# A change to a kernel

A Trainium2 kernel in raw Bass. Each change is traced through the code before it is run; then its result is given, and at the end why.

## The inputs

From the reference program:

~~~python
D_MODEL = 1024
BATCH = 1
SEQ = 512
DEPTH = 1
DEC_BATCH = 8
DEC_SEQ = 4
PAST_LEN = 1024
PAGE_SIZE = 128
D_MIX = D_MODEL
D_A = D_MIX // 4
G_A = 4
GD_A = D_A // G_A
CHUNK = 128
HEAD_DIM = 64
H_B = (D_MIX - D_A) // HEAD_DIM
D_B = H_B * HEAD_DIM
D_IN = 2 * D_A + 3 * D_B
DILATED = ((128, 1), (512, 4), (2048, 16))
WIN_MAX = max(w for w, _ in DILATED)
QBLK = 128
ROT_DIM = HEAD_DIM // 4
ROPE_THETA = 500000.0
PEER_HEADS = 8
N_KEYS = 128
N_EXPERTS = N_KEYS * N_KEYS
D_KEY = 256
DK_HALF = D_KEY // 2
TOPK = 16
TOK_BLK = 256
EPS = 1e-6
NEG = -1e30
kernel_name = "hybrid_gmlp_dilated_peer_step"
_drawn_inputs = setup_inputs
def setup_inputs(seed: int = 0) -> dict:
    key = jax.random.key(seed)
    ks = jax.random.split(key, 20)
    buf = min(WIN_MAX, PAST_LEN)
    f32 = jnp.float32
    nrm = lambda k, shape, sc: jax.random.normal(k, shape, f32) * sc
    return {
        "x_prompt": nrm(ks[0], (BATCH, SEQ, D_MODEL), 1.0),
        "x_sample": nrm(ks[1], (DEC_BATCH, DEC_SEQ, D_MODEL), 1.0),
        "cache_k_win": nrm(ks[2], (DEPTH, DEC_BATCH, buf, H_B, HEAD_DIM), 1.0),
        "cache_v_win": nrm(ks[3], (DEPTH, DEC_BATCH, buf, H_B, HEAD_DIM), 1.0),
        "attn_norm": 1.0 + nrm(ks[4], (DEPTH, D_MODEL), 0.02),
        "w_in": nrm(ks[5], (DEPTH, D_MODEL, D_IN), D_MODEL ** -0.5),
        "ln_v_g": 1.0 + nrm(ks[6], (DEPTH, D_A), 0.02),
        "ln_v_b": nrm(ks[7], (DEPTH, D_A), 0.02),
        "w_s": nrm(ks[8], (DEPTH, G_A, CHUNK, CHUNK), CHUNK ** -0.5),
        "b_s": 1.0 + nrm(ks[9], (DEPTH, G_A, CHUNK), 0.1),
        "w_out": nrm(ks[10], (DEPTH, D_MIX, D_MODEL), D_MIX ** -0.5),
        "ffn_norm": 1.0 + nrm(ks[11], (DEPTH, D_MODEL), 0.02),
        "peer_w_q": nrm(ks[12], (DEPTH, D_MODEL, PEER_HEADS * D_KEY), D_MODEL ** -0.5),
        "peer_sub_keys": nrm(ks[13], (DEPTH, PEER_HEADS, 2, N_KEYS, DK_HALF), DK_HALF ** -0.5),
        "peer_u": nrm(ks[14], (DEPTH, N_EXPERTS, D_MODEL), D_MODEL ** -0.5),
        "peer_v": nrm(ks[15], (DEPTH, N_EXPERTS, D_MODEL), 0.25),
        "final_norm": 1.0 + nrm(ks[16], (D_MODEL,), 0.02),
    }
def setup_inputs(seed=0):
    import zlib
    import numpy as np
    out = dict(_drawn_inputs(seed))
    spreads = {}
    factors = {'attn_norm': 2.829,
     'ln_v_g': 19.484,
     'ln_v_b': 20.205,
     'ffn_norm': 9.695,
     'final_norm': 23.367}
    for name, (base, spread) in spreads.items():
        noise = np.random.default_rng([zlib.crc32(name.encode()), seed]).standard_normal(out[name].shape)
        drawn = base * np.exp(spread * noise) if base else spread * noise
        out[name] = __import__('jax').numpy.asarray(drawn.astype(out[name].dtype))
    for name, factor in factors.items():
        out[name] = (out[name] * factor).astype(out[name].dtype)
    return out
~~~

## The kernel

This version passes the check below. Parts that the changes do not touch are left out, as marked.

~~~python
import math
from contextlib import ExitStack
import numpy as np
import concourse.bass as bass
from concourse import mybir
from concourse.alu_op_type import AluOpType as ALU
ACT = mybir.ActivationFunctionType
AX = mybir.AxisListType
F32 = mybir.dt.float32
U32 = mybir.dt.uint32
P = 128
D = 1024
KD = D // P
SEQ = 512
NB, NS = 8, 4
NSAMP = NB * NS
PAST = 1024
DA, DB, NH, HD = 256, 768, 12, 64
GA = 4
PAIRS = NH // 2
TOK = SEQ + NSAMP
TILES = [(t * P, P) for t in range(SEQ // P)] + [(SEQ, NSAMP)]
NT = len(TILES)
SAMP = NT - 1
HALF = DB // 2
CHUNKS = [("uv", 0, 2 * DA)] + [(n, 2 * DA + i * DB + j * HALF, HALF)
# ... lines 27 to 30 left out
STRIDED = 128
NEAR = 512
CK = STRIDED + NEAR
NEWK = NSAMP
SROWS = NH * NS
SCOLS = CK + NEWK
CG, NCG = 32, 3
OUT_COLS = ((0, 192), (192, 384), (384, 512))
GROWS = SROWS // NCG
HEADS = 8
NKEYS = 128
TOPK = 16
SLOTS = HEADS * TOPK
UR, VR = 6, 6
RING = 3
GROUPS = P // NSAMP
LINKS = 13
# ... lines 48 to 57 stand in the diff
          y_p, y_s, k_p, v_p, k_s, v_s, gv_s):
    ctx = ExitStack()
    with ctx:
        def sb(name, n, dt=F32):
            return ctx.enter_context(nc.sbuf_tensor(name, [P, n], dt))
        def sem(name):
            return ctx.enter_context(nc.semaphore(name))
        area_w = sb("area_w", 16384)
# ... lines 66 to 70 left out
        def cut(area, a, *dims):
            n = math.prod(dims)
            v = area[:, a:a + n]
            if len(dims) == 2:
                v = v.rearrange("p (a b) -> p a b", a=dims[0])
            if len(dims) == 3:
                v = v.rearrange("p (a b c) -> p a b c", a=dims[0], b=dims[1])
            return v
        PIECE = KD * 512
        w_ring = [cut(area_w, s * PIECE, KD, 512) for s in range(RING)]
# ... lines 81 to 89 stand in the diff
        s_first = cut(area_w, RING * PIECE + D, HEADS, 2 * NKEYS)
        cand = cut(area_w, RING * PIECE + 3 * D, TOPK * TOPK)
        cand_left = cut(area_w, RING * PIECE + 3 * D + 256, TOPK * TOPK)
        hot = [cut(area_w, RING * PIECE + 3 * D + 512 + c * 256, TOPK, TOPK) for c in range(2)]
        qT = cut(area_r, 0, PAIRS, TOK)
        kT = cut(area_r, PAIRS * TOK, PAIRS, TOK)
        v_ring = [cut(area_r, s * D, D) for s in range(VR)]
        u_ring = [cut(area_r, 2 * PAIRS * TOK + s * D, D) for s in range(UR)]
        keys = cut(area_r, 2 * PAIRS * TOK + UR * D, 2 * HEADS * NKEYS)
        h_stage = u_ring
        xn_first = u_ring[UR - 1]
        featT = cut(area_t, 0, KD, TOK)
        x_tile = [x_first] + [cut(area_x, t * D, D) for t in range(1, NT)]
        SR = 4
# ... lines 104 to 113 left out
        QB = PAIRS * CG
        q_blk = [cut(area_x, SR * SCOLS + 1024 + s * QB, QB) for s in range(2)]
        OROWS = (NCG - 1) * CG + GROWS
        o_stage = cut(area_x, SR * SCOLS + 1024 + 2 * QB, DB // NCG)
# ... lines 118 to 164 left out
        pos = rtu[:, 2 * TOPK:3 * TOPK]
        digit = [rtu[:, (3 + c) * TOPK:(4 + c) * TOPK] for c in range(2)]
        bank = [ctx.enter_context(nc.psum_tensor(f"bank{i}", [P, 2, 512], F32)) for i in range(4)]
        def half(i):
            return bank[i // 2][:, i % 2, :]
        def wide(i, n):
            return bank[i].rearrange("p a b -> p (a b)")[:, 0:n]
        acc = bank[0]
        x_cur = wide(1, D)
# ... lines 174 to 183 stand in the diff
        squared, h_ready, h_turned, hT_ready = sem("squared"), sem("h_ready"), sem("h_turned"), sem("hT_ready")
        proj_done, proj_read = sem("proj_done"), sem("proj_read")
        vn_ready = sem("vn_ready")
        roped, qk_turned, qkT_ready = sem("roped"), sem("qk_turned"), sem("qkT_ready")
        ws_ready, wsb_ready = sem("ws_ready"), sem("wsb_ready")
        mixed_done, gated, g_turned, gT_ready = sem("mixed_done"), sem("gated"), sem("g_turned"), sem("gT_ready")
        qb_ready, scored, masked, exped, normed = (sem("qb_ready"), sem("scored"), sem("masked"), sem("exped"),
                                                   sem("normed"))
        p_turned, pT_ready, pv_done, att_ready = sem("p_turned"), sem("pT_ready"), sem("pv_done"), sem("att_ready")
        o_copied, o_turned = sem("o_copied"), sem("o_turned")
        out_done, x2_ready, squared2, xn_ready = sem("out_done"), sem("x2_ready"), sem("squared2"), sem("xn_ready")
        xn_turned, xnT_ready = sem("xn_turned"), sem("xnT_ready")
        qz, wz = sem("qz"), sem("wz")
        q_done, q_copied = [sem(f"q_done{c}") for c in range(2)], [sem(f"q_copied{c}") for c in range(2)]
        s_done, s_ready = sem("s_done"), sem("s_ready")
        tops_exped = sem("tops_exped")
        u_landed = [sem(f"u_landed{s}") for s in range(UR)]
        v_landed = [sem(f"v_landed{s}") for s in range(VR)]
        u_free, v_free = sem("u_free"), sem("v_free")
        gelu_done, w_ready, w_turned, wd_ready = sem("gelu_done"), sem("w_ready"), sem("w_turned"), sem("wd_ready")
        passed = sem("passed")
        samp_gates = sem("samp_gates")
        eid_ready, eidx_ready, eid_samp_ready = sem("eid_ready"), sem("eidx_ready"), sem("eid_samp_ready")
        eid_turned, eidT_ready = sem("eid_turned"), sem("eidT_ready")
        route_link = sem("route_link")
        acc_read, y_squared, y_ready = sem("acc_read"), sem("y_squared"), sem("y_ready")
        block = ctx.enter_context(nc.Block())
        NC = len(CHUNKS)
# ... lines 212 to 222 left out
        def units_through(m):
            return m + 1 if m < NC else NC + (NT - 1) * (m - NC + 1)
        ATT, GROUP = [], []
        for pr in range(PAIRS):
            GROUP.append([len(ATT), len(ATT) + 1])
            ATT += [(2 * pr, 0), (2 * pr + 1, 0)]
        NG0, NU0 = len(GROUP), len(ATT)
        n_pairs = PAIRS * (NT - 2)
        for i in range(n_pairs):
# ... lines 232 to 240 stand in the diff
        def grouped(t):
            return t == SAMP
        def span(u):
            return (P, (u[1] + 1) * P) if u[0] != "s" else (NCG * CG, SCOLS)
# ... lines 245 to 248 left out
        def score_psum(u, n):
            return half(u % 2)[:, 0:n] if ATT[u][0] != "s" else wide(0, n)
        U_OF = [SLOTS] * (NT - 1) + [SLOTS // GROUPS]
        U_END = [sum(U_OF[:t + 1]) for t in range(NT)]
        V_OF = [n for _, n in TILES]
        V_END = [sum(V_OF[:t + 1]) for t in range(NT)]
# ... lines 255 to 265 stand in the diff
            engine.wait_ge(what, value)
            engine.sem_inc(passed, 1)
        N_FIRST, N_CONST = 7, 1 + 2 * NB + 1 + 2
        @block.sync
        def _(sp):
            def load_x(t):
                a, n = TILES[t]
                src = x_p[a:a + n, :] if t < SAMP else x_s
                sp.dma_start(x_tile[t][0:n, :], src).then_inc(x_in[t], 16)
# ... lines 275 to 279 left out
            def load_w_o(i):
                k0 = i * (KD // 2) * P
                sp.dma_start(w_o_half[i], w_out[k0:k0 + KD // 2 * P, :].rearrange("(k p) n -> p k n", p=P)).then_inc(
                    w_out_in, 16)
            def load_wq(dst, h, landed):
                sp.dma_start(dst, w_q[:, 2 * P * h:2 * P * (h + 1)].rearrange("(k p) n -> p k n", p=P)).then_inc(landed, 16)
# ... lines 286 to 293 left out
            sp.dma_start(gain[:], gains[0:1, :].broadcast_to([P, D])).then_inc(gain_in, 16)
# ... lines 295 to 309 left out
            sp.dma_start(keys, keysT).then_inc(keys_in, 16)
            sp.wait_ge(h_ready, NT)
            sp.dma_start(gain[:], gains[1:2, :].broadcast_to([P, D])).then_inc(gain_in, 16)
# ... lines 313 to 316 left out
            for h in range(6, HEADS):
                load_wq(wq_first[h], h, wq_in[h])
            for i in range(2):
                store_k(i)
            for m in range(NC, 2 * NC):
                if m < NC + RING:
                    sp.wait_ge(q_done[1], 4 + 2 * (m - NC))
                else:
                    sp.wait_ge(proj_done, units_through(m - RING))
# ... lines 326 to 349 stand in the diff
            for t in range(1, NT):
                load_x(t)
            for h in range(2, HEADS):
                sp.wait_ge(q_done[1], HEADS + h - 1)
                load_wq(wq_ring[h % 2], h, wq_again[h % 2])
            sp.wait_ge(xn_ready, NT)
            sp.dma_start(gain[:], gains[2:3, :].broadcast_to([P, D])).then_inc(gain_in, 16)
# ... lines 357 to 368 left out
        def _(pe):
# ... lines 370 to 381 left out
            def turn_qk(i):
# ... lines 383 to 387 left out
                src = (q_of(i) if CHUNKS[c][0] == "q" else k_stage[k_at[c, t]])
# ... lines 389 to 435 left out
            def scores(u):
                unit = ATT[u]
# ... lines 438 to 440 left out
                elif u >= 2:
                    pe.wait_ge(masked, u - 1)
                if not sample:
                    h, t = unit
                    r0, pr = HD * (h % 2), h // 2
                    n = (t + 1) * P
                    mm = pe.matmul(score_psum(u, n), qT[r0:r0 + HD, pr, t * P:(t + 1) * P], kT[r0:r0 + HD, pr, 0:n],
                                   start=True, stop=True)
# ... lines 449 to 456 stand in the diff
                                pr = 2 * g + i
                                mm = pe.matmul(wide(0, D)[CG * g:CG * g + CG, lo:hi],
                                               q_blk[b % 2][:, pr * CG:(pr + 1) * CG],
                                               src[:, pr, :], start=(i == 0), stop=(i == 1))
                mm.then_inc(scored, 1)
            def turn_probs(u):
                r, n = span(ATT[u])
# ... lines 464 to 475 left out
            def outputs(us):
                for u in us:
                    pe.wait_ge(pT_ready, u + 1)
                    if u >= 2:
                        pe.wait_ge(att_ready, u - 1)
                u, unit, out = us[0], ATT[us[0]], half(6 + us[0] % 2)
                if unit[0] != "s":
                    t = unit[1]
                    for j in range(t + 1):
                        for u in us:
                            h = ATT[u][0]
                            r0 = HD * (h % 2)
                            mm = pe.matmul(half(6 + u % 2)[r0:r0 + HD, 0:P], v_tok[:, j, h * HD:(h + 1) * HD],
                                           prob_of(u)[:, j * P:(j + 1) * P], start=(j == 0), stop=(j == t))
                            if j == t and u == us[0]:
                                mm.then_inc(pv_done, 1)
                else:
                    b = unit[1]
                    pe.wait_ge(vc_in, 16 * (b + 1))
# ... lines 495 to 503 left out
                mm.then_inc(pv_done, 1)
            def turn_outputs(u):
                pe.wait_ge(o_copied, ATT[u][1] + 1)
# ... lines 507 to 509 left out
            def attend(lo, hi):
                def group(i):
                    return GROUP[i] if lo <= i < hi else []
                for i in range(lo, hi + 3):
# ... lines 514 to 518 left out
                    for u in group(i - 1):
                        turn_probs(u)
                    if group(i - 2):
                        outputs(group(i - 2))
            def project_out(t, c):
                a, n = TILES[t]
                v = 2 * t + c
                if v >= 2:
# ... lines 527 to 533 stand in the diff
                                       start=(k == 0), stop=(k == KD - 1))
                else:
                    for k in range(KD):
                        for g, (lo, hi) in enumerate(OUT_COLS):
                            pe.matmul(ps[CG * g:CG * g + n, 0:hi - lo], featT[:, k, a:a + n],
                                      w(k, c * 512 + lo, c * 512 + hi), start=(k == 0), stop=False)
                    pe.wait_ge(x_in[t], 32)
                    for g, (lo, hi) in enumerate(OUT_COLS):
                        mm = pe.matmul(ps[CG * g:CG * g + n, 0:hi - lo], ident[0:n, 0:n],
                                       x_tile[t][0:n, c * 512 + lo:c * 512 + hi], start=False, stop=True)
                mm.then_inc(out_done, 1)
            def turn_xn(t):
                n = TILES[t][1]
                pe.wait_ge(xn_ready, t + 1)
                for i in range(2):
                    v = 2 * t + i
                    if v >= 2:
                        pe.wait_ge(xnT_ready, v - 1)
                    for k in range(4):
                        f = (i * 4 + k) * P
                        mm = turn(half(6 + i)[:, k * P:k * P + n], xn_tile[t][0:n, f:f + P], n)
                    mm.then_inc(xn_turned, 1)
            def queries(r, h):
                a, n = ((0, P), (P, REST))[r]
                i = HEADS * r + h
                w = wq_first[h] if r == 0 else wq_ring[h % 2]
                if r == 0:
                    pe.wait_ge(wq_in[h], 16)
                else:
                    pe.wait_ge(wq_again[h % 2], 16 * (h // 2 + 1))
                for c in range(2):
                    if i >= 1:
                        pe.wait_ge(q_copied[c], i)
                    for k in range(KD):
                        mm = pe.matmul(half(4 + c)[:, 0:n], w[:, k, c * P:(c + 1) * P], featT[:, k, a:a + n],
                                       start=(k == 0), stop=(k == KD - 1))
                    mm.then_inc(q_done[c], 1)
            def key_scores(r, h):
                i = HEADS * r + h
                for c in range(2):
                    pe.wait_ge(q_copied[c], i + 1)
                for t in ([0], range(1, NT))[r]:
                    a, n = TILES[t]
                    k = h if r == 0 else HEADS + (NT - 1) * h + t - 1
                    if k >= 2:
                        pe.wait_ge(s_ready, k - 1)
                    for c in range(2):
                        col = q_col_first[c] if r == 0 else q_col_rest[c][:, a - P:a - P + n]
                        ps = half(6 + k % 2)[0:n, c * NKEYS:(c + 1) * NKEYS]
                        mm = pe.matmul(ps, col, keys[:, (2 * h + c) * NKEYS:(2 * h + c + 1) * NKEYS], start=True, stop=True)
                    mm.then_inc(s_done, 1)
            def turn_eid(t):
                pe.wait_ge(eidx_ready, HEADS * (t + 1))
                if t >= 1:
                    pe.wait_ge(eidT_ready, t)
                    pe.wait_ge(s_ready, HEADS * NT)
                turn(half(6)[:, 0:P], eidx[:], P).then_inc(eid_turned, 1)
            def turn_weights(t):
                pe.wait_ge(w_ready, t + 1)
                if t >= 1:
                    pe.wait_ge(wd_ready, t)
                turn(half(7)[:, 0:P], hid[t % 2], P).then_inc(w_turned, 1)
            def start_sum(t):
                n = TILES[t][1]
                if t >= 1:
                    pe.wait_ge(acc_read, t)
                for c in range(2):
                    if t < SAMP:
                        pe.matmul(acc[0:n, c, :], ident[0:n, 0:n], x_tile[t][0:n, c * 512:(c + 1) * 512],
                                  start=True, stop=False, skip_group_check=True)
                    else:
                        rows = ident[0:n, 0:n].rearrange("p (m g) -> p g m", g=GROUPS)
                        for g in range(GROUPS):
                            pe.matmul(acc[CG * g:CG * g + n // GROUPS, c, :], rows[:, g],
                                      x_tile[t][0:n, c * 512:(c + 1) * 512], start=True, stop=False, skip_group_check=True)
                pe.wait_ge(wd_ready, t + 1)
            def weigh(t, j):
                i = (V_END[t - 1] if t else 0) + j
                s, c, g = i % VR, j // GROUPS, j % GROUPS
                m = CG if t < SAMP else NSAMP // GROUPS
                pe.wait_ge(v_landed[s], 16 * (i // VR + 1))
                for e in range(2):
                    mm = pe.matmul(acc[CG * g:CG * g + m, e, :], wd[g][:, c * CG:c * CG + m],
                                   v_ring[s][:, e * 512:(e + 1) * 512], start=False, stop=False, skip_group_check=True)
                mm.then_inc(v_free, 1)
# ... lines 619 to 630 left out
            pe.wait_ge(proj_read, NC)
            pe.wait_ge(gT_ready, 1)
            attend(0, NG0)
            pe.wait_ge(w_out_in, 32)
            pe.wait_ge(att_ready, NU0)
            project_out(0, 0)
            project_out(0, 1)
# ... lines 638 to 640 left out
            turn_h(4)
            pe.wait_ge(hT_ready, 4)
            turn_xn(0)
# ... lines 644 to 653 stand in the diff
            for u in range(NC, len(UNITS) + 2):
                if u < len(UNITS):
                    project(u)
                if u - 2 >= NC and UNITS[u - 2] in qk_at:
# ... lines 658 to 661 left out
            for t in range(1, NT):
                turn_gated(t)
            pe.wait_ge(qkT_ready, len(QK))
# ... lines 665 to 692 stand in the diff
                        turn_eid(t)
                    turn_weights(t)
                start_sum(t)
                for j in range(V_OF[t]):
                    weigh(t, j)
                    if 1 <= t < SAMP - 1 and j == EID_AT:
                        turn_eid(t + 1)
        @block.scalar
        def _(act):
            def copy(out, src, scale=1.0):
                return nc.scalar.activation(out, src, ACT.Copy, scale=scale)
# ... lines 704 to 715 left out
            def copy_turned(t):
# ... lines 717 to 719 left out
                for c in range(2):
                    src = bank[b][:, c, :].rearrange("p (k n) -> p k n", k=4)[:, :, 0:n]
                    ins = copy(featT[:, 4 * c:4 * c + 4, a:a + n], src)
                ins.then_inc(hT_ready, 1)
            def copy_qkT(i):
# ... lines 725 to 729 left out
                src = half(4 + i % 2)[:, 0:3 * P].rearrange("p (k n) -> p k n", k=3)[:, :, 0:n]
                copy(dst[:, b:b + 3, a:a + n], src).then_inc(qkT_ready, 1)
            def read_projection(u):
# ... lines 733 to 737 left out
                if kind == "uv":
                    copy(u_tok[0:n, t, :], ps[0:n, 0:DA])
                    raw = ps[CG:CG + n, 0:DA] if grouped(t) else ps[0:n, DA:2 * DA]
                    copy(vn[0:n, t, :], raw).then_inc(proj_read, 1)
# ... lines 742 to 763 left out
            def copy_gT(t):
                a, n = TILES[t]
                act.wait_ge(g_turned, t + 1)
                src = half(6 + t % 2)[:, 0:2 * P].rearrange("p (k n) -> p k n", k=2)[:, :, 0:n]
                copy(featT[:, 0:2, a:a + n], src).then_inc(gT_ready, 1)
# ... lines 769 to 774 left out
            def copy_pT(u):
                r, n = span(ATT[u])
                act.wait_ge(p_turned, u + 1)
                if u >= 2:
                    act.wait_ge(pv_done, u - 1)
                if ATT[u][0] != "s":
                    copy(prob_of(u)[:, 0:n], half(4 + u % 2)[:, 0:n]).then_inc(pT_ready, 1)
                else:
                    m = CK // P * SROWS
                    copy(prob_of(u)[:, 0:m], half(4 + u % 2)[:, 0:m])
                    copy(prob_of(u)[0:NEWK, m:m + SROWS], half(4 + u % 2)[0:NEWK, m:m + SROWS]).then_inc(pT_ready, 1)
            def sample_queries(b):
                if b >= 2:
                    act.wait_ge(scored, samp_at[b - 2] + 1)
                for i in range(2):
                    for s in range(2):
                        c = i * 2 * NS + s * NS
                        dst = q_blk[b % 2].rearrange("p (r w) -> p r w", w=CG)[HD * s:HD * s + HD, i::2, c:c + NS]
                        ins = copy(dst, qT[HD * s:HD * s + HD, i::2, SEQ + NS * b:SEQ + NS * b + NS])
                ins.then_inc(qb_ready, 1)
# ... lines 795 to 807 stand in the diff
                if t == 0:
                    act.wait_ge(qk_turned, 2)
                nc.scalar.activation(xn_tile[t][0:n, :], x_tile[t][0:n, :], ACT.Square,
                                     accum_out=ssq[0:n, t:t + 1]).then_inc(summed, 1)
                root(t, summed, NT + t, squared2)
            def copy_xnT(t):
                a, n = TILES[t]
                for i in range(2):
                    act.wait_ge(xn_turned, 2 * t + i + 1)
                    src = half(6 + i).rearrange("p (k n) -> p k n", k=4)[:, :, 0:n]
                    copy(featT[:, 4 * i:4 * i + 4, a:a + n], src).then_inc(xnT_ready, 1)
            def copy_q(r, h):
                i = HEADS * r + h
                n = (P, REST)[r]
                for c in range(2):
# ... lines 823 to 828 left out
                    copy(dst, half(4 + c)[:, 0:n]).then_inc(q_copied[c], 1)
            def copy_s(r, h):
                for t in ([0], range(1, NT))[r]:
# ... lines 832 to 835 left out
                    copy(dst, half(6 + k % 2)[0:n, 0:2 * NKEYS]).then_inc(s_ready, 1)
            def exp_tops(t):
                n = TILES[t][1]
                act.wait_ge(route_link, (t + 1) * HEADS * LINKS)
                nc.scalar.activation(tops[0:n], tops[0:n], ACT.Exp).then_inc(tops_exped, 1)
            def gelu(t):
                act.wait_ge(u_free, UR + U_END[t])
                m = U_OF[t]
                nc.scalar.activation(hid[t % 2][:, 0:m], hid[t % 2][:, 0:m], ACT.Gelu).then_inc(gelu_done, 1)
            def copy_weights(t):
                if t < SAMP:
                    act.wait_ge(w_turned, t + 1)
                else:
                    act.wait_ge(w_ready, t + 1)
                act.wait_ge(wz, GROUPS)
                if t >= 1:
                    act.wait_ge(v_free, VR + V_END[t - 1])
                for g in range(GROUPS):
                    if t < SAMP:
                        ins = copy(wd[g][:, 0:D:CG + 1], half(7)[:, CG * g:CG * (g + 1)])
                    else:
                        m = NSAMP // GROUPS
                        src = wT_final.rearrange("p (m g) -> p g m", g=GROUPS)[:, g]
                        ins = copy(wd[g][:, 0:m * (CG + 1):CG + 1], src)
                ins.then_inc(wd_ready, 1)
            def read_sum(t):
                n = P
                act.wait_ge(v_free, VR + V_END[t])
                copy(x_tile[t][0:n, :], acc[0:n].rearrange("p a b -> p (a b)")).then_inc(acc_read, 1)
# ... lines 865 to 893 left out
            for u in range(NC, len(UNITS) + 2):
# ... lines 895 to 899 left out
                if u - 2 >= NC and UNITS[u - 2] in qk_at:
                    copy_qkT(qk_at[UNITS[u - 2]])
            for t in range(1, NT):
                copy_gT(t)
            act.wait_ge(qz, 2)
            act.wait_ge(qkT_ready, len(QK))
# ... lines 906 to 925 stand in the diff
                    copy_q(1, h + 1)
            for t in range(1, NT):
                if t < SAMP:
                    exp_tops(t)
                if t == SAMP - 1:
                    exp_tops(SAMP)
                gelu(t)
                read_sum(t - 1)
                copy_weights(t)
# ... lines 935 to 938 left out
        def _(dve):
# ... lines 940 to 970 left out
            def rotate(i, u):
# ... lines 972 to 975 left out
                src = (q_stage_first[i % 2] if i < 2 else q_stage[i % 3]) if CHUNKS[c][0] == "q" else k_stage[k_at[c, t]]
# ... lines 977 to 993 left out
            def mask_max(u):
                unit = ATT[u]
                r, n = span(unit)
                st = att[:, 4 * (u % SR):4 * (u % SR) + 4]
                dve.wait_ge(scored, u + 1)
# ... lines 999 to 1005 left out
                else:
                    b = unit[1]
                    negated(score_of(u)[0:r, 0:CK], wide(0, CK)[0:r], smask[0:r, :], st[0:r, 1:2])
                    then(negated(score_of(u)[0:r, CK:n], wide(0, n)[0:r, CK:n], snew[0:r, b, :], st[0:r, 3:4]))
                    vec.tensor_tensor(st[0:r, 0:1], st[0:r, 1:2], st[0:r, 3:4], ALU.min).then_inc(masked, 1)
            def normalise(u):
                r, n = span(ATT[u])
                st = att[:, 4 * (u % SR):4 * (u % SR) + 4]
                dve.wait_ge(exped, u + 1)
# ... lines 1015 to 1034 stand in the diff
                        w = OROWS + 2 * NS
                        src = half(6 + u % 2)[HD * s:HD * s + HD, a:a + 2 * w].rearrange("p (r w) -> p r w", w=w)
                        ins = vec.tensor_copy(featT[HD * s:HD * s + HD, 2 + 2 * g:4 + 2 * g,
                                                    SEQ + NS * b:SEQ + NS * b + NS], src[:, :, 0:NS])
                ins.then_inc(att_ready, 1)
            def attend(lo, hi, between):
                def group(i):
                    return GROUP[i] if lo <= i < hi else []
                for i in range(lo, hi + 3):
                    for u in group(i):
                        mask_max(u)
                    for u in group(i - 3):
                        if ATT[u][0] == "s":
                            store_sample(u)
                    between(i, 0)
                    for u in group(i):
# ... lines 1051 to 1057 stand in the diff
                scaled_norm(t, xn_tile[t][0:n, :], x_tile[t][0:n, :]).then_inc(xn_ready, 1)
            def add_x(t):
                n = TILES[t][1]
# ... lines 1061 to 1072 left out
            def route(k):
# ... lines 1074 to 1130 left out
                if t < SAMP:
                    a = (t % 2) * SLOTS + h * TOPK
                    vec.tensor_tensor(eid[0:n, a:a + TOPK], eidf[0:n, :], pick[1][0:n, :], ALU.add).then_inc(eid_ready, 1)
# ... lines 1134 to 1143 left out
            def finish_gates(t):
                n = TILES[t][1]
                dve.wait_ge(tops_exped, t + 1)
                out = (gate[0:n, :] if t < SAMP else gate_samp[0:n, :]).rearrange("p (h k) -> p h k", h=HEADS)
                then(vec.tensor_reduce(den8[0:n, :], tops[0:n], AX.X, ALU.add))
                then(vec.reciprocal(rden8[0:n, :], den8[0:n, :]))
                then(vec.tensor_tensor(out, tops[0:n], rden8[0:n, :].unsqueeze(2).to_broadcast([n, HEADS, TOPK]), ALU.mult))
                if t == SAMP:
                    then(to_groups(gate_grp, gate_samp))
            def copy_eidT(t):
                dve.wait_ge(eid_turned, t + 1)
                if t >= 2:
                    dve.wait_ge(v_free, VR + V_END[t - 2])
                vec.tensor_copy(eidT[:, (t % 2) * SLOTS:(t % 2 + 1) * SLOTS], half(6)[:, 0:P]).then_inc(eidT_ready, 1)
# ... lines 1158 to 1163 left out
            def sample_indices_turned():
                a = (SAMP % 2) * SLOTS
                dve.wait_ge(v_free, VR + V_END[SAMP - 2])
                vec.transpose(eidT[:, a:a + NSAMP], eid[:, a:a + NSAMP]).then_inc(eidT_ready, 1)
            def set_x(t):
                if t >= 1:
                    dve.wait_ge(u_free, UR + U_END[t - 1])
# ... lines 1171 to 1177 left out
            def dots_to(end):
                while made_dots[0] < end:
                    i = made_dots[0]
                    made_dots[0] += 1
                    t, s = tile_of(i), i % UR
                    j = i - (U_END[t - 1] if t else 0)
                    if t >= 2 and j == 0:
                        dve.wait_ge(w_turned, t - 1)
                    dve.wait_ge(u_landed[s], 16 * (i // UR + 1))
                    vec.tensor_tensor_reduce(out=u_ring[s], in0=u_ring[s], in1=x_cur, scale=1.0, scalar=0.0,
                                             op0=ALU.mult, op1=ALU.add,
                                             accum_out=hid[t % 2][:, j:j + 1]).then_inc(u_free, 1)
            def weights(t):
                dve.wait_ge(gelu_done, t + 1)
                m = U_OF[t]
                g = gate[:] if t < SAMP else gate_grp[:]
                if t < SAMP:
                    vec.tensor_tensor(hid[t % 2], hid[t % 2], g, ALU.mult).then_inc(w_ready, 1)
                else:
                    then(vec.tensor_tensor(hid[0][:, 0:m], hid[0][:, 0:m], g, ALU.mult))
                    vec.transpose(hid[0][:, m:2 * m], hid[0][:, 0:m]).then_inc(w_ready, 1)
# ... lines 1199 to 1234 left out
            set_x(0)
            dve.wait_ge(h_turned, NT)
            dve.wait_ge(xn_turned, 2)
# ... lines 1238 to 1243 stand in the diff
                        ln_sums(t)
                if UNITS[u] in qk_at:
                    rotate(qk_at[UNITS[u]], u)
# ... lines 1247 to 1251 left out
                if u - NC in ROUTE_PROJ:
                    route(ROUTE_PROJ[u - NC])
                dots_to(dots_by_unit(u))
            dve.wait_ge(k_out, 16 * 2 * NT)
            dve.wait_ge(qkT_ready, len(QK))
            for s in range(2):
                vec.memset(q_blk[s], 0.0).then_inc(qz, 1)
# ... lines 1259 to 1276 stand in the diff
            set_x(1)
            route(HEADS)
            route(HEADS + 1)
            for t in range(1, NT):
                for h in range(STEPS[t]):
                    g = FIRST[t] + h
                    ks = ROUTE_STEP.get(g, [])
                    for i, k in enumerate(ks):
                        dots_to(g * TOPK + (i + 1) * TOPK // (len(ks) + 1))
                        if k == SAMP * HEADS:
                            finish_gates(SAMP - 1)
                        elif k % HEADS == 0 and 2 * HEADS <= k:
                            finish_gates(k // HEADS - 1)
                        route(k)
                        if k == HEADS * NT - 1:
                            finish_gates(SAMP)
                    dots_to((g + 1) * TOPK)
                    if t >= 2 and h == 1:
                        finish_y(t - 2)
                    if 2 <= t < SAMP and h == 6:
                        copy_eidT(t)
                    if g == 30:
                        sample_indices()
                if t < SAMP:
                    set_x(t + 1)
                weights(t)
                if t == 1:
                    copy_eidT(1)
                if t == SAMP - 1:
                    sample_indices_turned()
            finish_y(SAMP - 1)
            finish_y(SAMP)
        @block.gpsimd
        def _(pool):
            def const(dst, src, landed):
                nc.gpsimd.dma_start(dst, src).then_inc(landed, 16)
# ... lines 1313 to 1332 left out
            def gather_u(i):
                t = tile_of(i)
                j = i - (U_END[t - 1] if t else 0)
                if j % TOPK == 0:
                    pool.wait_ge(eid_ready, i // TOPK + 1)
                pool.wait_ge(u_free, i + 1)
                a = (t % 2) * SLOTS + j
                gather(u_ring, i % UR, u_tab, eid[:, a:a + 1], u_landed)
            def gather_v(t, j):
                i = (V_END[t - 1] if t else 0) + j
                if j == 0:
                    pool.wait_ge(eidT_ready, t + 1)
# ... lines 1345 to 1347 left out
                gather(v_ring, i % VR, v_tab, eidT[:, a:a + 1], v_landed)
            for i in range(U_END[0]):
                gather_u(i)
# ... lines 1351 to 1360 stand in the diff
                        if t + 1 < SAMP:
                            gather_u(U_END[t] + j)
                        elif j % 2 == 0 and j // 2 < U_OF[SAMP]:
                            gather_u(U_END[t] + j // 2)
# ... lines 1365 to 1393 left out
def kernel(x_prompt, x_sample, cache_k_win, cache_v_win, attn_norm, w_in, ln_v_g, ln_v_b, w_s, b_s, w_out,
# ... lines 1395 to 1399 left out
    arrays = dict(
        x_p=f(x_prompt)[0], x_s=f(x_sample).reshape(NSAMP, D),
        k_cache=f(cache_k_win)[0].reshape(NB, PAST, DB)[:, order].transpose(0, 2, 1),
        v_cache=f(cache_v_win)[0].reshape(NB, PAST, DB)[:, order],
# ... lines 1404 to 1424 left out
~~~

## The check

Each version is built for the chip and then run in the instruction-level simulator with its race detector on. The run must end, and the outputs must be finite and agree with the reference within bounds. A version can fail by a data race, a semaphore race, a deadlock, NaN or inf, wrong values, a read of memory that it has not written, or a refusal by the build. The simulator fills memory that was never written with NaN and refuses most reads of bytes that still belong to an earlier tile. The race detector takes semaphore waits and drains, with what follows from them, as order. Queue order serves between TensorE's matmuls and transposes, except in the row-tile case below; on another engine it does not order a compute instruction's write after an earlier compute instruction's read, whatever the distance. It also counts as data races, when nothing orders them, two engines on one PSUM bank and 32-partition quadrant, reads included; two matmuls from different row tiles of one tiling mode into one bank and quadrant; and two Pool instructions in which different Q7 cores both read or both write the same 16 partitions, the cores being counted from each operand's start partition. A wait on an engine's compute instruction covers its earlier compute instructions. Most reads of SBUF or PSUM bytes last written under another tensor's name are refused, padding included.

## Change 1, to the kernel above

~~~diff
--- before.py
+++ after.py
@@ -48,10 +48,14 @@
 STEPS = [HEADS] * (NT - 1) + [HEADS // GROUPS]
 FIRST = [sum(STEPS[:t]) for t in range(NT)]
 NSTEP = sum(STEPS)
-ROUTE_PROJ = {6: 2, 13: 3, 20: 4}
-ROUTE_ATT = {3: 5, 9: 6, 15: 7}
+DOTS_FIRST, DOTS_PROJ = 12, 68
+ROUTE_PROJ = {4: 2, 11: 3, 18: 4}
+ROUTE_ATT = {2: 5, 7: 6, 12: 7}
 ROUTE_STEP = {g: [g + 2] for g in range(HEADS, 3 * HEADS)} | {g: [2 * g - 22, 2 * g - 21] for g in range(24, 31)}
-V_LEAD = 32
+TOPS_ATT = 16
+V_LEAD = 64
+V_BESIDE = 10
+V_PER_HEAD = 8
 EID_AT = 92
 def build(nc, x_p, x_s, k_cache, v_cache, gains, w_in, ln_gb, w_sT, b_sT, w_out, w_q, keysT, u_tab, v_tab,
           ident_c, logc_c, smask_c, snew_c, rope_c, iota_c, tril_c, blockm_c,
@@ -81,9 +85,9 @@
         w_o_half = [cut(area_w, (1 + i) * PIECE, KD // 2, D) for i in range(2)]
         WQ = KD * 2 * P
         wq_first = [cut(area_w, (((h // 2) % RING) * 2 + h % 2) * WQ, KD, 2 * P) for h in range(HEADS)]
-        kc = cut(area_w, 0, PAIRS, CK)
-        vc = cut(area_w, PAIRS * CK, CK // P, DB)
-        w_o = cut(area_w, 0, KD, D)
+        kc = [cut(area_w, 2 * s * PIECE, PAIRS, CK) for s in range(2)]
+        vc = cut(area_w, PIECE, CK // P, DB)
+        w_o_cols = [cut(area_w, c * PIECE, KD, 512) for c in range(2)]
         wq_ring = [cut(area_w, 2 * PIECE + s * WQ, KD, 2 * P) for s in range(2)]
         s_rest = cut(area_w, 0, NT - 1, HEADS, 2 * NKEYS)
         x_first = cut(area_w, RING * PIECE, D)
@@ -174,10 +178,10 @@
         x_in = [sem(f"x_in{t}") for t in range(NT)]
         ident_in, first_in, consts_in, gain_in = sem("ident_in"), sem("first_in"), sem("consts_in"), sem("gain_in")
         w_in_sem = [sem(f"w_in{s}") for s in range(RING)]
-        w_out_in, w_out_again, keys_in = sem("w_out_in"), sem("w_out_again"), sem("keys_in")
+        w_out_in, w_out_again, keys_in = sem("w_out_in"), [sem(f"w_out_again{c}") for c in range(2)], sem("keys_in")
         wq_in = [sem(f"wq_in{h}") for h in range(HEADS)]
         wq_again = [sem(f"wq_again{s}") for s in range(2)]
-        kc_in, vc_in = sem("kc_in"), sem("vc_in")
+        kc_in, vc_in = [sem(f"kc_in{s}") for s in range(2)], sem("vc_in")
         k_out, v_out, y_out = sem("k_out"), sem("v_out"), sem("y_out")
         dv = sem("dv")
         eps_set, summed, ln_stats, ln_root = sem("eps_set"), sem("summed"), sem("ln_stats"), sem("ln_root")
@@ -232,9 +236,9 @@
             pr, t = i // (NT - 2), 1 + i % (NT - 2)
             GROUP.append([len(ATT), len(ATT) + 1])
             ATT += [(2 * pr, t), (2 * pr + 1, t)]
-            for b in range(i * NB // n_pairs, (i + 1) * NB // n_pairs):
+            if i % 2 == 1 and i // 2 < NB:
                 GROUP.append([len(ATT)])
-                ATT.append(("s", b))
+                ATT.append(("s", i // 2))
         NG = len(GROUP)
         samp_at = {b: ATT.index(("s", b)) for b in range(NB)}
         samp_group = {b: GROUP.index([samp_at[b]]) for b in range(NB)}
@@ -255,11 +259,10 @@
         NU, NV = U_END[-1], V_END[-1]
         def tile_of(i):
             return next(t for t in range(NT) if i < U_END[t])
-        DOTS_PROJ = 3 * TOPK
         N_REST_U = len(UNITS) - NC
         N_ITER = NG - NG0 + 3
         def dots_by_unit(u):
-            return DOTS_PROJ * (u - NC + 1) // N_REST_U
+            return DOTS_FIRST + (DOTS_PROJ - DOTS_FIRST) * (u - NC + 1) // N_REST_U
         def dots_by_group(i):
             return DOTS_PROJ + (SLOTS - DOTS_PROJ) * (i - NG0 + 1) // N_ITER
         def wait_apart(engine, what, value):
@@ -326,24 +329,37 @@
                 load_w(m)
             for i in range(2, 2 * NT):
                 store_k(i)
+            def load_kc(b):
+                sp.dma_start(kc[b % 2], k_cache[b][:, 0:CK].rearrange("(r p) n -> p r n", p=P)).then_inc(kc_in[b % 2], 16)
+            def load_vc(b):
+                sp.dma_start(vc, v_cache[b][0:CK, :].rearrange("(c p) n -> p c n", p=P)).then_inc(vc_in, 16)
+            def load_w_o_cols(c):
+                sp.dma_start(w_o_cols[c], w_out[:, c * 512:(c + 1) * 512].rearrange("(k p) n -> p k n", p=P)).then_inc(
+                    w_out_again[c], 16)
             sp.wait_ge(proj_done, len(UNITS))
-            for h in range(2):
-                load_wq(wq_ring[h], h, wq_again[h])
-            sp.dma_start(kc, k_cache[0][:, 0:CK].rearrange("(r p) n -> p r n", p=P)).then_inc(kc_in, 16)
-            sp.dma_start(vc, v_cache[0][0:CK, :].rearrange("(c p) n -> p c n", p=P)).then_inc(vc_in, 16)
+            load_kc(0)
+            load_vc(0)
+            load_kc(1)
             sp.wait_ge(proj_read, len(UNITS))
             for t, (a, n) in enumerate(TILES):
                 dst, a = (v_p, a) if t < SAMP else (v_s, 0)
                 sp.dma_start(dst[a:a + n, :], v_tok[0:n, t, :]).then_inc(v_out, 16)
             sp.wait_ge(vn_ready, NT)
             sp.dma_start(gv_s, vn[0:NSAMP, SAMP, :]).then_inc(v_out, 16)
-            for b in range(1, NB):
-                sp.wait_ge(scored, samp_at[b - 1] + 1)
-                sp.dma_start(kc, k_cache[b][:, 0:CK].rearrange("(r p) n -> p r n", p=P)).then_inc(kc_in, 16)
-                sp.wait_ge(pv_done, samp_at[b - 1] + 1)
-                sp.dma_start(vc, v_cache[b][0:CK, :].rearrange("(c p) n -> p c n", p=P)).then_inc(vc_in, 16)
-            sp.wait_ge(pv_done, samp_at[NB - 1] + 1)
-            sp.dma_start(w_o, w_out.rearrange("(k p) n -> p k n", p=P)).then_inc(w_out_again, 16)
+            for b in range(NB):
+                sp.wait_ge(scored, samp_at[b] + 1)
+                if b + 2 < NB:
+                    load_kc(b + 2)
+                elif b == NB - 2:
+                    load_w_o_cols(0)
+                else:
+                    for h in range(2):
+                        load_wq(wq_ring[h], h, wq_again[h])
+                sp.wait_ge(pv_done, samp_at[b] + 1)
+                if b + 1 < NB:
+                    load_vc(b + 1)
+                else:
+                    load_w_o_cols(1)
             sp.wait_ge(pv_done, len(ATT))
             sp.wait_ge(qb_ready, NB)
             sp.wait_ge(o_turned, NB)
@@ -449,8 +465,8 @@
                 else:
                     b = unit[1]
                     pe.wait_ge(qb_ready, b + 1)
-                    pe.wait_ge(kc_in, 16 * (b + 1))
-                    for lo, hi, src in ((0, 512, kc[:, :, 0:512]), (512, CK, kc[:, :, 512:CK]),
+                    pe.wait_ge(kc_in[b % 2], 16 * (b // 2 + 1))
+                    for lo, hi, src in ((0, 512, kc[b % 2][:, :, 0:512]), (512, CK, kc[b % 2][:, :, 512:CK]),
                                         (CK, SCOLS, kT[:, :, SEQ:TOK])):
                         for i in range(2):
                             for g in range(NCG):
@@ -527,7 +543,9 @@
                     pe.wait_ge(x2_ready, v - 1)
                 ps = half(4 + c)
                 def w(k, lo, hi):
-                    return w_o_half[k // (KD // 2)][:, k % (KD // 2), lo:hi] if t == 0 else w_o[:, k, lo:hi]
+                    if t == 0:
+                        return w_o_half[k // (KD // 2)][:, k % (KD // 2), lo:hi]
+                    return w_o_cols[c][:, k, lo - c * 512:hi - c * 512]
                 if t < SAMP:
                     for k in range(KD):
                         mm = pe.matmul(ps[0:n, :], featT[:, k, a:a + n], w(k, c * 512, (c + 1) * 512),
@@ -644,10 +662,12 @@
             pe.wait_ge(xnT_ready, 2)
             pe.wait_ge(keys_in, 16)
             pe.wait_ge(x2_ready, 2)
-            for h in range(HEADS + 1):
+            queries(0, 0)
+            key_scores(0, 0)
+            for h in range(1, HEADS + 1):
                 if h < HEADS:
                     queries(0, h)
-                if h >= 1:
+                if h >= 2:
                     key_scores(0, h - 1)
             pe.wait_ge(hT_ready, NT)
             pe.wait_ge(s_ready, HEADS)
@@ -665,28 +685,35 @@
             pe.wait_ge(gT_ready, NT)
             pe.wait_ge(proj_read, len(UNITS))
             attend(NG0, NG)
-            pe.wait_ge(w_out_again, 16)
             pe.wait_ge(att_ready, len(ATT))
             turn_eid(0)
-            for t in range(1, NT + 1):
-                if t < NT:
-                    project_out(t, 0)
-                    project_out(t, 1)
-                if t == 1:
-                    pe.wait_ge(eidT_ready, 1)
-                if t >= 2:
-                    turn_xn(t - 1)
+            pe.wait_ge(w_out_again[0], 16)
+            project_out(1, 0)
+            pe.wait_ge(w_out_again[1], 16)
+            project_out(1, 1)
+            turn_weights(0)
+            start_sum(0)
+            made = [0]
+            def weigh_first(n):
+                for j in range(made[0], made[0] + n):
+                    weigh(0, j)
+                made[0] += n
+            pe.wait_ge(eidT_ready, 1)
+            for t in range(2, NT + 1):
+                for c in range(2):
+                    if t < NT:
+                        project_out(t, c)
+                        weigh_first(V_BESIDE)
+                turn_xn(t - 1)
             pe.wait_ge(xnT_ready, 2 * NT)
             pe.wait_ge(x2_ready, 2 * NT)
             queries(1, 0)
-            turn_weights(0)
-            start_sum(0)
             for h in range(HEADS):
                 if h < HEADS - 1:
                     queries(1, h + 1)
                 key_scores(1, h)
-                for j in range(TOPK):
-                    weigh(0, TOPK * h + j)
+                weigh_first(V_PER_HEAD)
+            weigh_first(V_OF[0] - made[0])
             for t in range(1, NT):
                 if t < SAMP:
                     if t == 1:
@@ -795,13 +822,26 @@
             def attend(lo, hi):
                 def group(i):
                     return GROUP[i] if lo <= i < hi else []
-                for i in range(lo, hi + 1):
+                for i in range(lo, hi + 2):
                     for u in group(i):
                         exps(u)
                         if ATT[u][0] == "s" and ATT[u][1] + 2 < NB:
                             sample_queries(ATT[u][1] + 2)
                     for u in group(i - 1):
                         copy_pT(u)
+                    for u in group(i - 2):
+                        if ATT[u][0] != "s":
+                            store_heads(u)
+                    if i - NG0 == TOPS_ATT:
+                        exp_tops(0)
+            def store_heads(u):
+                h, t = ATT[u]
+                r0 = HD * (h % 2)
+                act.wait_ge(pv_done, u + 1)
+                if u:
+                    act.wait_ge(att_ready, u)
+                copy(featT[r0:r0 + HD, 2 + h // 2, t * P:(t + 1) * P],
+                     half(6 + u % 2)[r0:r0 + HD, 0:P]).then_inc(att_ready, 1)
             def square_x2(t):
                 n = TILES[t][1]
                 act.wait_ge(x2_ready, 2 * t + 2)
@@ -906,20 +946,19 @@
             sample_queries(0)
             sample_queries(1)
             attend(NG0, NG)
+            gelu(0)
             act.wait_ge(pv_done, len(ATT))
             act.wait_ge(v_out, 16 * (NT + 1))
-            exp_tops(0)
-            gelu(0)
             act.wait_ge(masked, len(ATT))
             for g in range(GROUPS):
                 copy(wd[g].rearrange("p (a b) -> p a b", a=KD), ident[:].unsqueeze(1).to_broadcast([P, KD, P]), 0.0).then_inc(wz, 1)
-            for t in range(1, NT + 1):
+            square_x2(1)
+            copy_weights(0)
+            for t in range(2, NT + 1):
                 if t < NT:
                     square_x2(t)
-                if t >= 2:
-                    copy_xnT(t - 1)
+                copy_xnT(t - 1)
             copy_q(1, 0)
-            copy_weights(0)
             for h in range(HEADS):
                 copy_s(1, h)
                 if h < HEADS - 1:
@@ -1015,20 +1054,13 @@
                 then(vec.reciprocal(st[0:r, 3:4], st[0:r, 2:3]))
                 vec.tensor_scalar(score_of(u)[0:r, 0:n], score_of(u)[0:r, 0:n], st[0:r, 3:4], None,
                                   ALU.mult).then_inc(normed, 1)
-            def store_heads(u):
-                unit = ATT[u]
+            def stage_sample(u):
                 dve.wait_ge(pv_done, u + 1)
-                out = half(6 + u % 2)
-                if unit[0] != "s":
-                    h, t = unit
-                    r0 = HD * (h % 2)
-                    vec.tensor_copy(featT[r0:r0 + HD, 2 + h // 2, t * P:(t + 1) * P],
-                                    out[r0:r0 + HD, 0:P]).then_inc(att_ready, 1)
-                else:
-                    vec.tensor_copy(o_stage[0:OROWS, :], out[0:OROWS, 0:DB // NCG]).then_inc(o_copied, 1)
+                vec.tensor_copy(o_stage[0:OROWS, :], half(6 + u % 2)[0:OROWS, 0:DB // NCG]).then_inc(o_copied, 1)
             def store_sample(u):
                 b = ATT[u][1]
                 dve.wait_ge(o_turned, b + 1)
+                dve.wait_ge(att_ready, u)
                 for g in range(NCG):
                     for s in range(2):
                         a = g * CG + s * NS
@@ -1051,7 +1083,8 @@
                         normalise(u)
                     between(i, 1)
                     for u in group(i - 2):
-                        store_heads(u)
+                        if ATT[u][0] == "s":
+                            stage_sample(u)
             def norm_x2(t):
                 n = TILES[t][1]
                 dve.wait_ge(squared2, t + 1)
@@ -1238,6 +1271,7 @@
             dve.sem_inc(u_free, UR)
             route(0)
             route(1)
+            dots_to(DOTS_FIRST)
             for u in range(NC, len(UNITS)):
                 for t in range(1, NT):
                     if u == STATS_AT[t]:
@@ -1259,18 +1293,18 @@
             def experts_between(i, j):
                 if j == 0 and i - NG0 in ROUTE_ATT:
                     route(ROUTE_ATT[i - NG0])
+                if j == 1 and i - NG0 == TOPS_ATT:
+                    finish_gates(0)
                 lo, hi = dots_by_group(i - 1), dots_by_group(i)
                 dots_to(lo + (hi - lo + 1) // 2 if j == 0 else hi)
             attend(NG0, NG, experts_between)
             dve.wait_ge(pv_done, len(ATT))
             dve.sem_inc(v_free, VR)
             copy_eidT(0)
-            finish_gates(0)
+            weights(0)
             for t in range(1, NT + 1):
                 if t < NT:
                     add_x(t)
-                if t == 1:
-                    weights(0)
                 if t >= 2:
                     norm_x2(t - 1)
             dve.wait_ge(xn_ready, 2)
@@ -1351,10 +1385,9 @@
             for j in range(V_LEAD):
                 gather_v(0, j)
             for j in range(V_OF[0] - V_LEAD):
-                gather_u(U_END[0] + j)
+                gather_u(U_END[0] + 2 * j)
+                gather_u(U_END[0] + 2 * j + 1)
                 gather_v(0, V_LEAD + j)
-            for j in range(V_OF[0] - V_LEAD, U_OF[1]):
-                gather_u(U_END[0] + j)
             for t in range(1, NT):
                 for j in range(V_OF[t]):
                     if t + 1 < NT:
~~~

### Trace

**Step 1. The hunks in order.**
- Constants: `DOTS_FIRST, DOTS_PROJ = 12, 68`, earlier `ROUTE_PROJ` and `ROUTE_ATT`, `TOPS_ATT`, `V_LEAD` 32 to 64, `V_BESIDE = 10`, `V_PER_HEAD = 8`.
- `area_w`: two `kc` slots, `vc` at PIECE, `w_o` split into two column halves.
- Semaphores: `w_out_again` and `kc_in` become pairs.
- Sample groups now follow every second pair.
- `dots_by_unit` starts at 12.
- SP: new load order for `kc`, `vc`, `w_o_cols`, `wq_ring`.
- PE: `kc[b % 2]`, `w_o_cols`, `key_scores(0, 0)` earlier, tile 0's `weigh` spread over output projection and queries.
- Act: takes `store_heads` (reads halves 6/7, increments `att_ready`), earlier `exp_tops(0)`, `gelu(0)`, `copy_weights(0)`.
- DVE: `stage_sample`, `store_sample` waits on `att_ready`, early dots, earlier `finish_gates(0)` and `weights(0)`.
- Pool: two `gather_u` per `gather_v` after the lead.

**Step 2. Area layout.** PIECE is 8·512 = 4096 floats. `kc[0]` covers 0..3840, `vc` 4096..7936, `kc[1]` 8192..12032. `w_o_cols` covers 0..4096 and 4096..8192; `wq_ring` covers 8192..12288. Nothing crosses the ring's 12288.

**Step 3. Can an SP load overwrite live data?** `kc(b+2)` follows `scored` for b in the same slot. At b = 6, slot 0 is finished and `load_w_o_cols(0)` takes it. At b = 7, slot 1 is finished and the `wq_ring` loads take it. `load_vc(b + 1)` follows `pv_done` of b, and `load_w_o_cols(1)` that of b = 7. The PE target `16 * (b // 2 + 1)` on `kc_in[b % 2]` gives 16, 16, 32, 32, ..., 64, with one load in flight per semaphore. These loads are ordered.

**Step 4. Sample groups.** `n_pairs` is 6·3 = 18. Odd i from 1 to 15 give b = 0..7, and i = 17 is excluded by `i // 2 < NB`. All eight samples appear once; relative sample groups are 2, 5, ..., 23.

**Step 5. Does `att_ready` race with two incrementers?** Act waits `act.wait_ge(att_ready, u)` and DVE waits `dve.wait_ge(att_ready, u)` before increment number u+1, so the increments form one chain. PE's `att_ready, u - 1` protects halves 6 and 7. For a pair after a sample, the second head's wait includes the sample's store. Act stores group i-2 in trip i, and PE needs group i-3 for `outputs(group(i - 2))`, which Act did one trip earlier or DVE did at the start of trip i. No cycle arises from these printed lines; where PE calls `turn_outputs` is left out.

**Step 6. `exp_tops(0)`.** The last tile-0 route is `ROUTE_ATT` 12:7, before trip 16. DVE's `finish_gates(0)` in trip 16 waits for Act's trip 16, which needs probabilities and outputs of groups 15 and 14, not DVE's later `stage_sample(14)`. The wait can be met.

**Step 7. Early dots.** `dots_by_unit` is 12 + 2(o+1) for offset o. Head 2 is first needed at o = 10 (route at 4), head 3 at o = 18 (route at 11), head 4 at o = 26 (route at 18). `dots_to(12)` uses head 0 only. By the end of attention `dots_by_group` reaches 68 + 60·29/29 = 128.

**Step 8. First-tile queries.** `key_scores(0, 0)` needs only `q_copied` 1, and `queries(0, 1)` also only 1. Act's call order is left out. Halves 6/7 are free after `xnT_ready, 2`.

**Step 9. Early weights for tile 0.** DVE `weights(0)` needs `gelu_done`, which Act gives straight after attention. PE projects tile 1, then turns the weights into half 7 and `start_sum(0)` waits `wd_ready, 1`. That wait lets Act finish reading half 7 before `turn_xn(1)` writes it. `acc` is bank 0, whose score readers are covered by `att_ready, len(ATT)`. `copy_eidT(0)` reads half 6, and `pe.wait_ge(eidT_ready, 1)` precedes `turn_xn(1)`.

**Step 10. How many v rows does PE demand before tile 1's head 1?** The loop `for t in range(2, NT + 1)` weighs at t = 2, 3, 4, two times each, 10 rows: 60 rows, 0..59. Then `queries(1, 0)`. At h = 0: `queries(1, 1)`, `key_scores(1, 0)`, `weigh_first(8)`, which is rows 60..67. Only at h = 1 does `key_scores(1, 1)` follow, later in PE's stream.

**Step 11. How many v rows can Pool deliver by then?** The lead gives v 0..63. Then the loop issues:
- j = 0: u128, u129, v64
- j = 1: u130, u131, v65
- j = 2: u132, u133, v66
- j = 3: u134, u135, v67

`gather_u` has `pool.wait_ge(u_free, i + 1)`. `u_free` is 6 from `dve.sem_inc(u_free, UR)` plus one per dot: 134 after tile 0's 128 dots. u133 needs 134 and passes; u134 needs 135 and holds Pool. So v67 waits behind dot 128.

**Step 12. Can DVE perform dot 128?** DVE runs `set_x(1)`, `route(HEADS)`, `route(HEADS + 1)`, and only then the step loop with `dots_to(136)` at g = 8. `route(8)` is fed by `key_scores(1, 0)`, which also satisfies u128's `eid_ready` 9. `route(9)` is tile 1, head 1, whose scores come from `key_scores(1, 1)` through `copy_s(1, 1)`. The wait inside `route` is left out, but its input has no other source.

**Step 13. The cycle.** PE's `weigh(0, 67)` has s = 1 and waits `v_landed[1]` for 16·12. Slot 1's gathers are 1, 7, ..., 61 (eleven) and 67 (the twelfth). PE therefore waits for v67, Pool for dot 128, DVE for `route(9)`, and `route(9)` for `key_scores(1, 1)` behind PE's wait. The Trainium skill's architecture page says each engine has its own instruction stream and meets the others through semaphores, so nothing passes a held wait.

**Step 14. Could the old version have met this?** It weighed 16 rows per head from zero with a lead of 32, so head 1's scores stood behind row 15 only. The new demand of 68 rows exceeds the supply of 67 by one.

**Step 15. Weighing.** The cycle is fixed by counts and holds on every schedule. Step 5's new ordering closes, and possible aliases of left-out buffers remain unjudged. The forecast is a hang in the second round of queries, with PE in head 0's weighing and DVE in `route(9)`.

Verdict before the run: it deadlocks (chance of passing: 4 in 100).

### Result

The version deadlocked.

~~~text
DeadlockException: Deadlock detected!
simulate(): machine quiescent with 17 timeline(s) still parked — deadlock:
  Core 0: ACT waits for PE, PE waits for PL, PL waits for DVE, DVE waits for ACT.
  Core 0: ACT is stuck at I-4910 (Activation, kernel.py:730): s_done (Sem176) is 12 and must be >= 13. PE I-2452 (Matmult, kernel.py:601) would add 1, but comes 21 instructions after I-2427, where PE is stuck; 27 more instructions would add to it.
  Core 0: PE is stuck at I-2427 (Matmult, kernel.py:634): v_landed1 (Sem186) is 176 and must be >= 192. PL I-10229 (DMACopy, kernel.py:1364) would add 16, but comes 5 instructions after I-10220, where PL is stuck; 79 more instructions would add to it.
  Core 0: PL is stuck at I-10220 (RegisterMove, just before kernel.py:1364): u_free (Sem191) is 134 and must be >= 135. DVE I-14021 (ISA, kernel.py:1220) would add 1, but comes 
~~~

## Trying a fix

Step 13 of the trace found this cycle. PE's `v_landed1` 176 of 192 is row 67, Pool's `u_free` 134 of 135 is u134, and Act's `s_done` 12 of 13 is `key_scores(1, 1)`. DVE's own entry is cut. `V_PER_HEAD = 8` demands the missing row.

~~~diff
--- before.py
+++ after.py
@@ -56,5 +56,5 @@
 V_LEAD = 64
 V_BESIDE = 10
-V_PER_HEAD = 8
+V_PER_HEAD = 5
 EID_AT = 92
 def build(nc, x_p, x_s, k_cache, v_cache, gains, w_in, ln_gb, w_sT, b_sT, w_out, w_q, keysT, u_tab, v_tab,
~~~

Before head 1's scores PE now needs 65 rows; Pool supplies 67. Before head 2's it needs 70; dots to 136 allow 71, so 7 or 6 would still hang. Later heads need 75, 80, 85, 90, 95 against 79, 87, 95, 103, 111. The closing `weigh_first` takes the remaining 28 rows after all key scores. The margin of one row is exact counting; races in left-out aliases or later tiles remain the main risk. Chance of passing: 84 in 100.

The patched version deadlocked.

~~~text
DeadlockException: Deadlock detected!
simulate(): machine quiescent with 44 timeline(s) still parked — deadlock:
  core 0 I-10850: parked on SemWait { wait: SyncWait { sync_type: semaphore, id: 191, ant_name: Some("u_free"), wait_mode: sem_ge_imm, wait_value: Some(239), wait_reg: None }, receive_overhead_ns: 8 }
  core 0 I-189: parked on SemWait { wait: SyncWait { sync_type: semaphore, id: 207, ant_name: Some("y_ready"), wait_mode: sem_ge_imm, wait_value: Some(1), wait_reg: None }, receive_overhead_ns: 0 }
  core 0 I-2795: parked on DeviceAcquire { device: Engine { engine: PE, component: WAIT_STAGE }, role: OTHER, parts: DeviceParts { mask: 65535, mode: 0 } }
  core 0 I-2795: parked on SemWait { wait: SyncWait { sync_type: semaphore, id: 190, ant_name: Some("v_landed5"), wait_mode: sem_ge_imm, wait_value: Some(320), wait_reg: None }, receive_overhead_ns: 29 }
[cut]
~~~

### A second try, on top of the first

The first fault is gone: the run passes row 67 and reaches a second one it hid. `v_landed5` 320 is slot 5's twentieth gather, row 119. `u_free` 239 is the wait of u238, which stands at j = 55 just before v119. DVE has thus made 232 dots, the point `dots_to(232)` before `route(16)` at g = 14. The message is cut before DVE; a left-out wait in `route(16)` is likely on `turn_eid(1)`, which PE issues only after tile 0's weighing. With two `gather_u` per `gather_v`, v127 stands behind u255 and needs 250 dots; in the kernel before the change it stood behind u223 and needed 218. Row 127 must need at most 232. Three u rows per two v rows restore 218 and keep the longer lead, whatever the left-out wait is.

~~~diff
--- before.py
+++ after.py
@@ -1386,7 +1386,9 @@
                 gather_v(0, j)
             for j in range(V_OF[0] - V_LEAD):
-                gather_u(U_END[0] + 2 * j)
-                gather_u(U_END[0] + 2 * j + 1)
+                for i in range(3 * j // 2, 3 * (j + 1) // 2):
+                    gather_u(U_END[0] + i)
                 gather_v(0, V_LEAD + j)
+            for i in range(3 * (V_OF[0] - V_LEAD) // 2, U_OF[1]):
+                gather_u(U_END[0] + i)
             for t in range(1, NT):
                 for j in range(V_OF[t]):
~~~

The paired loop now issues 96 u rows, so all of tile 0's v rows can land by 218 dots, below the stop at 232; the remaining 32 u rows follow as before the change. Supply before heads 1, 2 and 3 becomes 68, 73 and 84 rows against 65, 70 and 75, so the first cycle stays shut. Every u row is still gathered once, in order. What remains is a race or value fault in left-out aliases that both hangs hid. Chance of passing: 85 in 100.

The patched version passed the check.

The pass confirms the count of 218 dots against the stop at 232; it does not name the wait in `route(16)`, a guess at left-out lines, and the patched version was not run on a chip. If the guess is right, "Row 127 must need at most 232" holds only while `turn_eid(1)` follows the weighing; turning it among the last rows is another place to mend. The two tries together cure both cycles, giving up three rows per head beside the queries and part of the two-to-one `gather_u` lead.

## Why change 1 failed

The deciding rule is the code's in-order semaphore waits: work that feeds another engine must not stand behind a row whose gather needs that engine's later progress. The kernel before the change was protected at head 1's scores because only 16 rows stood before them, against a lead of 32.

The second fault obeys the same rule at the end of tile 0. The closing `weigh_first` stands before `turn_eid(1)`, and each late v row stands behind the u rows issued ahead of it on Pool's queue. Those u rows need dots that DVE makes only after `route(16)`. That this route waits for the turned indices of tile 1 rests on a left-out line. Before the change one u row went with each v row, so the last v row came ahead of that stop.

The first order comes from printed waits and the reported cycle; the second rests in part on the left-out wait. The architecture page's separate instruction streams mean a chip would hang as well.

The trace in hindsight. The forecast was right about the first hang. Steps 10 to 13 decided it, and these hold: 68 rows demanded, 67 deliverable, and the cycle PE, Pool, DVE, ACT back to PE. Step 12 rested on a left-out line, the wait inside `route`; the message's "DVE waits for ACT" and the missing `s_done` settle the score path. Step 5 left the unprinted `turn_outputs` calls open; the run got past attention, so no hang arose there. The trace stopped at this cycle and did not count the closing rows against `route(16)`, where the first try then hung. Its forecast had looked for races in left-out aliases and had checked supply only before each head's scores. The patched version passed, so no race or wrong value was hidden behind the two hangs.

To carry over. When a change moves consumption of a gathered stream ahead of work that feeds another engine, count rows consumed before each such point, up to the last row, against the lead plus what the gather queue can issue, including the other gathers interleaved on that queue and the waits they carry.
